# A change to a kernel

A Trainium2 kernel in Tile. Each change is traced through the code before it is run; then its result is given, and at the end why.

## The inputs

From the reference program:

~~~python
D_MODEL = 1024
BATCH = 1
SEQ = 256
DEPTH = 2
N_EVEN = (DEPTH + 1) // 2
N_ODD = DEPTH // 2
N_Q_HEADS = 8
N_KV_HEADS = 2
HEAD_DIM = 64
Q_GROUP = N_Q_HEADS // N_KV_HEADS
WINDOW = 128
ATTN_BLOCK = 128
ALIBI_MAX = 8.0
CONV_WIDTH_B = D_MODEL // 2
CONV_GROUPS_B = 8
CONV_K_B = 3
Q_DIM = N_Q_HEADS * HEAD_DIM
KV_DIM = N_KV_HEADS * HEAD_DIM
EVEN_IN = Q_DIM + 2 * KV_DIM + 3 * CONV_WIDTH_B
EVEN_MIX = Q_DIM + CONV_WIDTH_B
EVEN_SPLITS = (Q_DIM, Q_DIM + KV_DIM, Q_DIM + 2 * KV_DIM, Q_DIM + 2 * KV_DIM + CONV_WIDTH_B, Q_DIM + 2 * KV_DIM + 2 * CONV_WIDTH_B)
LRU_WIDTH = D_MODEL
LRU_HEADS = 8
LRU_HEAD_DIM = LRU_WIDTH // LRU_HEADS
CONV_K_C = 4
LRU_C = 8.0
D_FF = (D_MODEL * 7) // 2
N_EXPERTS = 8
TOP_K = 2
MOE_BLOCK = 128
NORM_EPS = 1e-6
NEG_INF = -1e30
kernel_name = 'hybrid_swa_shortconv_rglru_moe'
~~~

The reference program's inputs, by name, type and shape:

~~~text
x: float32 [1, 256, 1024]
norm_mix: float32 [2, 1024]
norm_ffn: float32 [2, 1024]
hy_w_in: float32 [1, 1024, 2304]
hy_q_gain: float32 [1, 64]
hy_k_gain: float32 [1, 64]
hy_sinks: float32 [1, 8]
hy_conv_w: float32 [1, 3, 512]
hy_w_out: float32 [1, 1024, 1024]
rg_w_in: float32 [1, 1024, 2048]
rg_conv_w: float32 [1, 4, 1024]
rg_conv_b: float32 [1, 1024]
rg_gate_a_w: float32 [1, 8, 128, 128]
rg_gate_a_b: float32 [1, 1024]
rg_gate_x_w: float32 [1, 8, 128, 128]
rg_gate_x_b: float32 [1, 1024]
rg_lambda: float32 [1, 1024]
rg_w_out: float32 [1, 1024, 1024]
ffn_w_gate: float32 [1, 1024, 3584]
ffn_w_up: float32 [1, 1024, 3584]
ffn_w_down: float32 [1, 3584, 1024]
moe_router: float32 [1, 1024, 8]
moe_w_gate: float32 [1, 8, 1024, 3584]
moe_w_up: float32 [1, 8, 1024, 3584]
moe_w_down: float32 [1, 8, 3584, 1024]
~~~

## The kernel

This version passes the check below. Lines that stand in the diff are not repeated here, as marked.

~~~python
from contextlib import ExitStack
import numpy as np
import concourse.bass as bass
import concourse.tile as tile
from concourse import mybir
from concourse.masks import make_identity
F32 = mybir.dt.float32
F32R = mybir.dt.float32r
I32 = mybir.dt.int32
U32 = mybir.dt.uint32
AF = mybir.ActivationFunctionType
OP = mybir.AluOpType
AX = mybir.AxisListType
PSUM = bass.MemoryType.PSUM
P = 128
S = 256
D = 1024
KC = D // P
DFF = 3584
NF = DFF // 512
NE = 8
# ... lines 22 to 66 stand in the diff
for _k, _c in CHUNKS:
    OFF[_k] = (_o, _c)
    _o += _c * P
NW = _o
def body(ctx, tc, x_d, w_d, prm_d, bv_d, rt_d, out_d):
# ... lines 72 to 84 stand in the diff
        return f"{s}_{uid[0]}"
    def b8(dt=F32R):
        return t8.tile([P, 2048], dt, tag="b8", name=nm("b8"))
    def b4(dt=F32):
# ... lines 89 to 124 stand in the diff
        T.matmul(o, a[0], b[1], start=False, stop=False)
        T.matmul(o, a[1], b[0], start=False, stop=last)
    def rsqrt(ss, n, inv):
        v, y, z = s16(), s16(), s16()
        v, y, z = v[:, :n], y[:, :n], z[:, :n]
        V.tensor_scalar(v, ss, inv, EPS, OP.mult, OP.add)
        V.tensor_scalar(y.bitcast(I32), v.bitcast(I32), 1, None, OP.logical_shift_right)
        V.tensor_scalar(y.bitcast(I32), y.bitcast(I32), -1, 0x5F3759DF, OP.mult, OP.add)
        V.tensor_scalar(v, v, -0.5, None, OP.mult)
        for _ in range(3):
            V.tensor_mul(z, y, y)
# ... lines 136 to 199 stand in the diff
    G.affine_select(dm, dm, pattern=[[1, S]], compare_op=OP.is_ge, fill=1e33, base=-1, channel_multiplier=-1)
    qg = cst.tile([P, HD], F32, name="qg")
# ... lines 202 to 257 stand in the diff
                T.matmul(pp[i % 2][:, (i // 2) * nk:(i // 2 + 1) * nk], qT[o:o + HD, h // 2, ts_],
                         kT[o:o + HD, kv, 0:nk], start=True, stop=True)
            for i in range(4):
                V.scalar_tensor_tensor(sc[:, i, :], dm[:, S - nk:S], -(2.0 ** -(g0 + i + 1)),
                                       pp[i % 2][:, (i // 2) * nk:(i // 2 + 1) * nk], OP.mult, OP.add)
            mx, den, es = s16(), s16(), s16()
            mx, den, es = mx[:, 0:4], den[:, 0:4], es[:, 0:4]
            V.tensor_reduce(mx, sc, AX.X, OP.max)
            V.tensor_tensor(mx, mx, sink[:, g0:g0 + 4], OP.max)
            V.tensor_sub(es, sink[:, g0:g0 + 4], mx)
            V.tensor_scalar(mx, mx, -1.0, None, OP.mult)
            A.activation(es, es, AF.Exp)
            for h in range(4):
                A.activation(sc[:, h, :], sc[:, h, :], AF.Exp, bias=mx[:, h:h + 1], accum_out=den[:, h:h + 1])
# ... lines 272 to 342 stand in the diff
    V.reciprocal(z8, z8)
    V.tensor_mul(z8, z8, u8)
    V.tensor_mul(y8, z8, z8)
    V.memset(q8, 2.0 / 19)
    for k in range(17, 0, -2):
        V.tensor_mul(q8, q8, y8)
        V.tensor_scalar(q8, q8, 2.0 / k, None, OP.add)
    V.tensor_mul(q8, q8, z8)
    V.tensor_scalar(z8, lam, -1.0, 0.0, OP.mult, OP.max)
# ... lines 352 to 369 stand in the diff
            V.tensor_scalar(xc[:, h, :], xb[:, h, :], col("cwr", n * 4 + 3), col("cb", n), OP.mult, OP.add)
            for k in (2, 1, 0):
                V.scalar_tensor_tensor(xc[:, h, 3 - k:S], xb[:, h, 0:S - 3 + k], col("cwr", n * 4 + k),
# ... lines 373 to 383 stand in the diff
                mm3(q, (gh[:, c], gl[:, c]), (xh[:, hh], xl[:, hh]), True, True)
                A.activation(o[:, hh], q, AF.Sigmoid, bias=col(bk, 4 * i + h))
        for h in range(4):
            hh = slice(h * S, (h + 1) * S)
            V.tensor_scalar(r[:, hh], r[:, hh], nsp[:, 4 * i + h:4 * i + h + 1], None, OP.mult)
        av, th = b4(), b4()
        A.activation(av, r, AF.Exp)
        A.activation(th, r, AF.Tanh)
        V.tensor_mul(r, av, av)
# ... lines 393 to 399 stand in the diff
        for h in range(4):
# ... lines 401 to 471 stand in the diff
        if base:
            rk = sm.tile([P, 2, NE], F32, tag="rk", name=nm("rk"))
            V.tensor_scalar(rk, rank, -float(base), None, OP.add)
# ... lines 475 to 489 stand in the diff
                    if on_act:
# ... lines 491 to 543 stand in the diff
                A.activation(sg, pg, AF.Sigmoid)
                V.tensor_mul(sg, pg, sg)
                V.tensor_mul(sg, pu, sg)
# ... lines 547 to 566 stand in the diff
    with tc.If(most > P):
        experts(P)
        store()
def _lay_out(i):
    f32 = np.float32
# ... lines 572 to 603 stand in the diff
    def cols(k, a):
# ... lines 605 to 621 stand in the diff
    arrays = _lay_out(inputs)
# ... lines 623 to 631 stand in the diff
~~~

## The check

Each version is built for the chip and then run in the instruction-level simulator with its race detector on. The run must end, and the outputs must be finite and agree with the reference within bounds. A version can fail by a data race, a semaphore race, a deadlock, NaN or inf, wrong values, a read of memory that it has not written, or a refusal by the build. The simulator fills memory that was never written with NaN and refuses most reads of bytes that still belong to an earlier tile. Tile gives a tile its slot at its first write; tiles of one tag take their slots in the order in which the code first writes them, while other ready work may be reordered; a deadlock over slots is found when the kernel is built.

## Change 1, to the kernel above

~~~diff
--- before.py
+++ after.py
@@ -22,45 +22,38 @@
 NH = 8
 HD = 64
 EPS = 1e-6
+N_RING = 8
+N_HL = 6
+PRIO = 150
 PRM = {}
 _n = 0
-for _k, _c in (("cwb", 12), ("cwr", 32), ("cb", 8), ("gab", 8), ("gxb", 8), ("lam", 8)):
+for _k, _c in (("nm0", 8), ("nf0", 8), ("nm1", 8), ("nf1", 8), ("cwb", 12), ("cwr", 32), ("cb", 8),
+               ("gab", 8), ("gxb", 8), ("lam", 8)):
     PRM[_k] = _n
     _n += _c
 NPRM = _n
-BV = {"nm0": 0, "nf0": 1024, "nm1": 2048, "nf1": 3072, "qg": 4096, "kg": 4160, "sink": 4224}
-NBV = 4232
+NBV = 2 * HD + NH
 def _chunks():
-    c = []
-    for i in range(2):
-        c.append((f"qkv{i}", 3072))
+    c = [(f"qkv{i}", 1536) for i in range(4)]
     for i in range(4):
-        c.append((f"cub{i}", 3072))
-    for i in range(2):
-        c.append((f"wo{i}", 4096))
+        c += [(f"cu{i}", 2048), (f"b{i}", 1024)]
+    c += [(f"wo{i}", 2048) for i in (2, 3, 0, 1)]
     for f in range(NF):
-        c.append((f"fg{f}", 4096))
-        c.append((f"fu{f}", 4096))
+        for i in range(2):
+            c += [(f"fg{f}_{i}", 2048), (f"fu{f}_{i}", 2048)]
         if f:
-            c.append((f"fd{f - 1}", 4096))
-    c.append((f"fd{NF - 1}", 4096))
-    for i in range(2):
-        c.append((f"rx{i}", 4096))
-    c.append(("rg", 2048))
-    for i in range(2):
-        c.append((f"ry{i}", 4096))
-    for i in range(2):
-        c.append((f"ro{i}", 4096))
-    prev = None
+            c += [(f"fd{f - 1}_{i}", 2048) for i in range(2)]
+    c += [(f"fd{NF - 1}_{i}", 2048) for i in range(2)]
+    c += [("rx0", 2048), ("rx1", 2048), ("rg", 2048), ("rx2", 2048), ("rx3", 2048)]
+    c += [(f"ry{i}", 2048) for i in range(4)]
+    c += [(f"ro{i}", 2048) for i in range(4)]
+    prev = []
     for e in range(NE):
         for f in range(NF):
-            c.append((f"mg{e}_{f}", 4096))
-            c.append((f"mu{e}_{f}", 4096))
-            if prev:
-                c.append(prev)
-            prev = (f"md{e}_{f}", 4096)
-    c.append(prev)
-    return c
+            c += [(f"m{m}{e}_{f}_{i}", 2048) for m in "gu" for i in range(2)]
+            c += prev
+            prev = [(f"md{e}_{f}_{i}", 2048) for i in range(2)]
+    return c + prev
 CHUNKS = _chunks()
 OFF = {}
 _o = 0
@@ -72,13 +65,13 @@
     nc = tc.nc
     V, A, T, G = nc.vector, nc.scalar, nc.tensor, nc.gpsimd
     cst = ctx.enter_context(tc.tile_pool(name="cst", bufs=1))
-    ring = ctx.enter_context(tc.tile_pool(name="ring", bufs=4))
-    hl = ctx.enter_context(tc.tile_pool(name="hl", bufs=3))
+    ring = ctx.enter_context(tc.tile_pool(name="ring", bufs=N_RING))
+    hl = ctx.enter_context(tc.tile_pool(name="hl", bufs=N_HL))
     t8 = ctx.enter_context(tc.tile_pool(name="t8", bufs=4))
     t4 = ctx.enter_context(tc.tile_pool(name="t4", bufs=8))
     t2 = ctx.enter_context(tc.tile_pool(name="t2", bufs=6))
-    sm = ctx.enter_context(tc.tile_pool(name="sm", bufs=4))
-    psp = ctx.enter_context(tc.tile_pool(name="psp", bufs=2, space=PSUM))
+    sm = ctx.enter_context(tc.tile_pool(name="sm", bufs=6))
+    psp = ctx.enter_context(tc.tile_pool(name="psp", bufs=8, space=PSUM))
     uid = [0]
     def nm(s):
         uid[0] += 1
@@ -89,36 +82,40 @@
         return t4.tile([P, 1024], dt, tag="b4", name=nm("b4"))
     def b2(dt=F32):
         return t2.tile([P, 512], dt, tag="b2", name=nm("b2"))
-    def s16(n=16, dt=F32):
-        return sm.tile([P, n], dt, tag=f"s{n}", name=nm("s"))
-    def ps(tag):
-        return psp.tile([P, 512], F32, tag=tag, name=nm("ps" + tag))
-    x_sb = cst.tile([P, 2, D], F32, name="x_sb")
-    for t in range(2):
-        nc.sync.dma_start(x_sb[:, t, :], x_d[t * P:(t + 1) * P, :])
+    def b1(dt=F32):
+        return t2.tile([P, S], dt, tag="b1", name=nm("b1"), bufs=6)
+    def s16():
+        return sm.tile([P, 16], F32, tag="s16", name=nm("s"))
+    def ps():
+        return psp.tile([P, 512], F32, tag="ps", name=nm("ps"))
+    def k3(ap, k=KC):
+        return ap.rearrange("p (k s) -> p k s", k=k)
+    x_sb = cst.tile([P, KC, S], F32, name="x_sb")
     prm = cst.tile([P, NPRM], F32, name="prm")
+    small = cst.tile([P, NBV], F32, name="small")
+    rt = cst.tile([P, KC * NE], F32, name="rt")
     nc.scalar.dma_start(prm, prm_d)
-    small = cst.tile([P, NBV - 4096], F32, name="small")
-    nc.scalar.dma_start(small, bv_d[0:1, 4096:NBV].partition_broadcast(P))
-    rt = cst.tile([P, KC * NE], F32, name="rt")
+    for i in range(4):
+        nc.sync.dma_start(x_sb[:, 2 * i:2 * i + 2, :], x_d[:, i * 512:(i + 1) * 512].rearrange("p (k s) -> p k s", k=2))
+    nc.scalar.dma_start(small, bv_d[0:1, :].partition_broadcast(P))
+    nc.scalar.dma_start(rt, rt_d)
     def col(k, i):
         return prm[:, PRM[k] + i:PRM[k] + i + 1]
     ident = cst.tile([P, P], F32, name="ident")
     make_identity(nc, ident)
-    def load_gain(k):
-        g = b4()
-        nc.scalar.dma_start(g, bv_d[0:1, BV[k]:BV[k] + D].partition_broadcast(P))
-        return g
+    ones = cst.tile([P, P], F32, name="ones")
+    G.memset(ones, 1.0)
     def load(k):
         o, n = OFF[k]
-        w = ring.tile([P, 4096], F32, tag="w", name=nm("w"))
+        w = ring.tile([P, 2048], F32, tag="w", name=nm("w"))
         nc.sync.dma_start(w[:, :n], w_d[o:o + n * P].rearrange("(p n) -> p n", p=P))
         return w
-    def split(src, n):
-        h = hl.tile([P, 2048], F32R, tag="H", name=nm("H"))
-        l = hl.tile([P, 2048], F32R, tag="L", name=nm("L"))
-        A.activation(h[:, :n], src, AF.Copy)
-        V.tensor_sub(l[:, :n], src, h[:, :n].bitcast(F32))
+    def split(src, n=1024):
+        h = hl.tile([P, 1024], F32R, tag="H", name=nm("H"))
+        l = hl.tile([P, 1024], F32R, tag="L", name=nm("L"))
+        with tc.high_priority(offset=PRIO):
+            A.activation(h[:, :n], src, AF.Copy)
+            V.tensor_sub(l[:, :n], src, h[:, :n].bitcast(F32))
         return h, l
     def mm3(o, a, b, first, last):
         T.matmul(o, a[0], b[0], start=first, stop=False)
@@ -136,64 +133,81 @@
             V.tensor_mul(z, z, v)
             V.scalar_tensor_tensor(y, z, 1.5, y, OP.add, OP.mult)
         return y
-    def norm(t, g):
-        sq, ss = b4(), s16()
-        A.activation(sq, x_sb[:, t, :], AF.Square, accum_out=ss[:, 0:1])
-        r = rsqrt(ss[:, 0:1], 1, 1.0 / D)
-        h = b4()
-        V.scalar_tensor_tensor(h, x_sb[:, t, :], r[:, 0:1], g, OP.mult, OP.mult)
-        return h
     def hl_of(src, oh, ol):
         A.activation(oh, src, AF.Copy)
         V.tensor_sub(ol, src, oh.bitcast(F32))
-    def norm_T(g):
+    def scaled(gk):
         th, tl = b8(), b8()
-        th3 = th.rearrange("p (k s) -> p k s", k=KC)
-        tl3 = tl.rearrange("p (k s) -> p k s", k=KC)
+        th, tl = k3(th), k3(tl)
+        for k in range(KC):
+            A.activation(th[:, k, :], x_sb[:, k, :], AF.Copy, scale=col(gk, k))
+            V.scalar_tensor_tensor(tl[:, k, :], x_sb[:, k, :], col(gk, k), th[:, k, :].bitcast(F32),
+                                   OP.mult, OP.subtract)
+        return th, tl
+    def norm_factor(spread=True):
+        tot = b1(F32)
+        for k in range(KC):
+            if k == 0:
+                A.activation(tot, x_sb[:, k, :], AF.Square)
+            else:
+                sq = b1(F32)
+                A.activation(sq, x_sb[:, k, :], AF.Square)
+                G.tensor_add(tot, tot, sq)
+        p = ps()
         for t in range(2):
-            h = norm(t, g)
-            for i in range(2):
-                p = ps("a")
-                for k in range(4):
-                    T.transpose(p[:, k * P:(k + 1) * P], h[:, (4 * i + k) * P:(4 * i + k + 1) * P], ident)
-                hl_of(p.rearrange("p (k s) -> p k s", k=4),
-                      th3[:, 4 * i:4 * i + 4, t * P:(t + 1) * P], tl3[:, 4 * i:4 * i + 4, t * P:(t + 1) * P])
-        return th3, tl3
+            T.matmul(p[:, t:t + 1], tot[:, t * P:(t + 1) * P], ones[:, 0:1], start=True, stop=True)
+        r = cst.tile([P, 2], F32, name=nm("r"))
+        y = rsqrt(p[:, 0:2], 2, 1.0 / D)
+        V.tensor_copy(r, y)
+        if not spread:
+            return r, None
+        dg = b1(F32)
+        p = ps()
+        for t in range(2):
+            V.tensor_scalar(dg[:, t * P:(t + 1) * P], ident, y[:, t:t + 1], None, OP.mult)
+            T.matmul(p[:, t * P:(t + 1) * P], ones, dg[:, t * P:(t + 1) * P], start=True, stop=True)
+        rs = b1(F32)
+        A.activation(rs, p[:, 0:S], AF.Copy)
+        return r, rs
+    def two(rs):
+        return rs[:, None, :].to_broadcast([P, 2, S])
     def tok(a, k, t):
         return a[0][:, k, t * P:(t + 1) * P], a[1][:, k, t * P:(t + 1) * P]
-    def accs():
-        return [[ps("y"), ps("y")], [ps("t"), ps("t")]]
-    def down(k, m, k0, acc, first, last, nk=4):
-        w = load(k)
-        pc = [split(w[:, i * 2048:(i + 1) * 2048], 2048) for i in range(2)]
-        def one(t, i):
-            h, l = pc[i // 2]
-            for c in range(2):
-                o = (i % 2) * 1024 + c * 512
-                mm3(acc[t][c], tok(m, k0 + i, t), (h[:, o:o + 512], l[:, o:o + 512]),
-                    first and i == 0, last and i == nk - 1)
+    def down(keys, m, ks, acc, first, last):
+        pc = []
+        for key in keys:
+            w = load(key)
+            for i in range(2):
+                pc.append(split(w[:, i * 1024:(i + 1) * 1024]))
+        def one(i, d):
+            h, l = pc[i]
+            c = slice(d * P, (d + 1) * P)
+            f = first and i == 0
+            z = last and i == len(pc) - 1
+            o = acc[d // 2][:, (d % 2) * S:(d % 2 + 1) * S]
+            T.matmul(o, h[:, c], m[0][:, ks[i], :], start=f and d % 2 == 0, stop=False, skip_group_check=True)
+            T.matmul(o, h[:, c], m[1][:, ks[i], :], start=False, stop=False, skip_group_check=True)
+            T.matmul(o, l[:, c], m[0][:, ks[i], :], start=False, stop=z and d % 2 == 1, skip_group_check=True)
         if last:
-            for t in range(2):
-                for i in range(nk):
-                    one(t, i)
+            for d in range(KC):
+                for i in range(len(pc)):
+                    one(i, d)
+                if d % 2:
+                    v = x_sb[:, d - 1:d + 1, :]
+                    V.tensor_add(v, k3(acc[d // 2], 2), v)
         else:
-            for i in range(nk):
-                for t in range(2):
-                    one(t, i)
-    def add_x(acc):
-        for t in range(2):
-            for c in range(2):
-                v = x_sb[:, t, c * 512:(c + 1) * 512]
-                V.tensor_add(v, acc[t][c], v)
+            for i in range(len(pc)):
+                for d in range(KC):
+                    one(i, d)
     def wide(src, hT, o, n):
-        h, l = split(src, KC * n)
         for j in range(n // P):
+            h, l = split(src[:, j * 1024:(j + 1) * 1024])
             for k in range(KC):
-                c = slice(k * n + j * P, k * n + (j + 1) * P)
+                c = slice(k * P, (k + 1) * P)
                 mm3(o[:, j * S:(j + 1) * S], (h[:, c], l[:, c]), (hT[0][:, k, :], hT[1][:, k, :]),
                     k == 0, k == KC - 1)
-    g = load_gain("nm0")
-    hT = norm_T(g)
+    hT = scaled("nm0")
+    rtok, rs = norm_factor()
     dm = cst.tile([P, S], F32, name="dm")
     G.iota(dm, pattern=[[-1, S]], base=P, channel_multiplier=1, allow_small_or_imprecise_dtypes=True)
     G.affine_select(dm, dm, pattern=[[-1, S]], compare_op=OP.is_ge, fill=1e33, base=P, channel_multiplier=1)
@@ -202,56 +216,55 @@
     V.tensor_scalar(qg, small[:, 0:HD], HD ** -0.5, None, OP.mult)
     kg = small[:, HD:2 * HD]
     sink = small[:, 2 * HD:2 * HD + NH]
-    acc = accs()
-    for c in range(2):
+    acc = [[ps(), ps()], [ps(), ps()]]
+    for c in range(4):
         w = load(f"qkv{c}")
-        for i in range(2):
-            h, l = split(w[:, i * 1536:(i + 1) * 1536], 1536)
-            for j in range(2):
-                k = c * 4 + i * 2 + j
-                for t in range(2):
-                    for q, (a, n) in enumerate(((0, 512), (512, 256))):
-                        s_ = slice(j * 768 + a, j * 768 + a + n)
-                        mm3(acc[t][q][:, :n], tok(hT, k, t), (h[:, s_], l[:, s_]), k == 0, k == KC - 1)
-    qT = b4().rearrange("p (j s) -> p j s", j=4)
-    kT = b2().rearrange("p (j s) -> p j s", j=2)
+        for j in range(2):
+            k = 2 * c + j
+            h, l = split(w[:, j * 768:(j + 1) * 768], 768)
+            for t in range(2):
+                for q, (a, n) in enumerate(((0, 512), (512, 256))):
+                    mm3(acc[t][q][:, :n], tok(hT, k, t), (h[:, a:a + n], l[:, a:a + n]), k == 0, k == KC - 1)
+    qT = k3(b4(), 4)
+    kT = k3(b2(), 2)
     vs = b2().rearrange("p (t d) -> p t d", t=4)
     mixH, mixL = b8(), b8()
-    mix = (mixH.rearrange("p (k s) -> p k s", k=KC), mixL.rearrange("p (k s) -> p k s", k=KC))
+    mix = (k3(mixH), k3(mixL))
     for t in range(2):
         ts_ = slice(t * P, (t + 1) * P)
         qp, kp = acc[t][0], acc[t][1]
+        rt1 = rtok[:, t:t + 1]
+        qn = b4()
+        A.activation(qn[:, 0:512], qp, AF.Copy, scale=rt1)
+        A.activation(qn[:, 512:640], kp[:, 0:128], AF.Copy, scale=rt1)
+        A.activation(vs[:, t, :], kp[:, 128:256], AF.Copy, scale=rt1)
         sq, ss = b4(), s16()
-        A.activation(sq[:, 0:512], qp, AF.Square)
-        A.activation(sq[:, 512:640], kp[:, 0:128], AF.Square)
+        A.activation(sq[:, 0:640], qn[:, 0:640], AF.Square)
         V.tensor_reduce(ss[:, 0:10], sq[:, 0:640].rearrange("p (h d) -> p h d", d=HD), AX.X, OP.add)
         r = rsqrt(ss[:, 0:10], 10, 1.0 / HD)
-        qn = b4()
         q3 = qn[:, 0:512].rearrange("p (h d) -> p h d", d=HD)
-        V.tensor_mul(q3, qp.rearrange("p (h d) -> p h d", d=HD), r[:, 0:8, None].to_broadcast([P, 8, HD]))
+        V.tensor_mul(q3, q3, r[:, 0:8, None].to_broadcast([P, 8, HD]))
         V.tensor_mul(q3, q3, qg[:, None, :].to_broadcast([P, 8, HD]))
-        k3 = qn[:, 512:640].rearrange("p (h d) -> p h d", d=HD)
-        V.tensor_mul(k3, kp[:, 0:128].rearrange("p (h d) -> p h d", d=HD),
-                     r[:, 8:10, None].to_broadcast([P, 2, HD]))
+        kn3 = qn[:, 512:640].rearrange("p (h d) -> p h d", d=HD)
+        V.tensor_mul(kn3, kn3, r[:, 8:10, None].to_broadcast([P, 2, HD]))
         kd = qn[:, 640:896].rearrange("p (h u d) -> p h u d", u=2, d=HD)
         for u in range(2):
-            V.tensor_mul(kd[:, :, u, :], k3, kg[:, None, :].to_broadcast([P, 2, HD]))
-        A.activation(vs[:, t, :], kp[:, 128:256], AF.Copy)
-        p = ps("a")
+            V.tensor_mul(kd[:, :, u, :], kn3, kg[:, None, :].to_broadcast([P, 2, HD]))
+        p = ps()
         for j in range(4):
             T.transpose(p[:, j * P:(j + 1) * P], qn[:, j * P:(j + 1) * P], ident)
-        V.tensor_copy(qT[:, :, ts_], p.rearrange("p (j s) -> p j s", j=4))
-        p = ps("a")
+        A.activation(qT[:, :, ts_], k3(p, 4), AF.Copy)
+        p = ps()
         for j in range(2):
             T.transpose(p[:, j * P:(j + 1) * P], qn[:, 640 + j * P:640 + (j + 1) * P], ident)
-        V.tensor_copy(kT[:, :, ts_], p[:, 0:256].rearrange("p (j s) -> p j s", j=2))
+        A.activation(kT[:, :, ts_], k3(p[:, 0:256], 2), AF.Copy)
         nk = P * (t + 1)
         per = 512 // nk
-        pv = ps("y")
+        pv = ps()
         for kv in range(2):
             g0 = kv * 4
-            sc = b4()[:, 0:4 * nk].rearrange("p (h s) -> p h s", h=4)
-            pp = [ps("a"), ps("a")]
+            sc = k3(b4()[:, 0:4 * nk], 4)
+            pp = [ps(), ps()]
             for i in range(4):
                 h = g0 + i
                 o = (h % 2) * HD
@@ -272,71 +285,70 @@
             V.tensor_add(den, den, es)
             V.reciprocal(den, den)
             for h0 in range(0, 4, per):
-                p = ps("t")
+                p = ps()
                 pT = b2()
                 for i in range(per):
                     h = h0 + i
                     V.tensor_scalar(sc[:, h, :], sc[:, h, :], den[:, h:h + 1], None, OP.mult)
                     for b in range(t + 1):
                         T.transpose(p[:, i * nk + b * P:i * nk + (b + 1) * P], sc[:, h, b * P:(b + 1) * P], ident)
-                V.tensor_copy(pT, p)
+                A.activation(pT, p, AF.Copy)
                 for i in range(per):
                     h = g0 + h0 + i
                     o = (h % 2) * HD
                     for b in range(t + 1):
                         T.matmul(pv[o:o + HD, (h // 2) * P:(h // 2 + 1) * P], vs[:, b, kv * HD:(kv + 1) * HD],
                                  pT[:, i * nk + b * P:i * nk + (b + 1) * P], start=b == 0, stop=b == t)
-        hl_of(pv.rearrange("p (k s) -> p k s", k=4), mix[0][:, 0:4, ts_], mix[1][:, 0:4, ts_])
+        hl_of(k3(pv, 4), mix[0][:, 0:4, ts_], mix[1][:, 0:4, ts_])
     for i in range(4):
-        w = load(f"cub{i}")
-        p1, p2 = ps("b"), ps("b")
-        for j, o in enumerate((p1[:, 0:S], p1[:, S:2 * S], p2[:, 0:S])):
-            wide(w[:, j * 1024:(j + 1) * 1024], hT, o, P)
-        c_sb = b2()
+        p1, p2 = ps(), ps()
+        wide(load(f"cu{i}"), hT, p1, S)
+        wide(load(f"b{i}"), hT, p2, P)
         cu = b2()
-        cv = b2()
-        A.activation(c_sb[:, 0:S], p1[:, 0:S], AF.Copy)
-        V.tensor_mul(cu[:, 0:S], p1[:, S:2 * S], c_sb[:, 0:S])
-        V.tensor_scalar(cv[:, 0:S], cu[:, 0:S], col("cwb", i * 3 + 2), None, OP.mult)
+        with tc.high_priority(offset=PRIO):
+            V.tensor_mul(k3(cu, 2), k3(p1, 2), two(rs))
+        bb = b1(F32)
+        with tc.high_priority(offset=PRIO):
+            V.tensor_mul(bb, p2[:, 0:S], rs)
+        c_, u_ = cu[:, 0:S], cu[:, S:2 * S]
+        V.tensor_mul(u_, c_, u_)
+        V.tensor_scalar(c_, u_, col("cwb", i * 3 + 2), None, OP.mult)
         for k in (1, 0):
-            V.scalar_tensor_tensor(cv[:, 2 - k:S], cu[:, 0:S - 2 + k], col("cwb", i * 3 + k), cv[:, 2 - k:S],
+            V.scalar_tensor_tensor(c_[:, 2 - k:S], u_[:, 0:S - 2 + k], col("cwb", i * 3 + k), c_[:, 2 - k:S],
                                    OP.mult, OP.add)
-        V.tensor_mul(cv[:, 0:S], p2[:, 0:S], cv[:, 0:S])
-        hl_of(cv[:, 0:S], mix[0][:, 4 + i, :], mix[1][:, 4 + i, :])
-    acc = accs()
-    for i in range(2):
-        down(f"wo{i}", mix, 4 * i, acc, i == 0, i == 1)
-    add_x(acc)
-    g = load_gain("nf0")
-    hT = norm_T(g)
-    acc = accs()
+        V.tensor_mul(c_, bb, c_)
+        hl_of(c_, mix[0][:, 4 + i, :], mix[1][:, 4 + i, :])
+    acc = [ps() for _ in range(4)]
+    down(["wo2", "wo3"], mix, [4, 5, 6, 7], acc, True, False)
+    down(["wo0", "wo1"], mix, [0, 1, 2, 3], acc, False, True)
+    hT = scaled("nf0")
+    _, rs = norm_factor()
+    acc = [ps() for _ in range(4)]
     prev = None
     for f in range(NF + 1):
         cur = None
         if f < NF:
-            wg, wu = load(f"fg{f}"), load(f"fu{f}")
             fh, fl = b4(F32R), b4(F32R)
             for i in range(2):
-                pg, pu = ps("a"), ps("b")
-                wide(wg[:, i * 2048:(i + 1) * 2048], hT, pg, S)
-                wide(wu[:, i * 2048:(i + 1) * 2048], hT, pu, S)
-                sg = b2()
-                A.activation(sg, pg, AF.Sigmoid)
-                V.tensor_mul(sg, pg, sg)
+                pg, pu = ps(), ps()
+                wide(load(f"fg{f}_{i}"), hT, pg, S)
+                wide(load(f"fu{f}_{i}"), hT, pu, S)
+                sg, gg = b2(), b2()
+                V.tensor_mul(k3(gg, 2), k3(pg, 2), two(rs))
+                A.activation(sg, gg, AF.Sigmoid)
+                V.tensor_mul(k3(gg, 2), k3(gg, 2), two(rs))
+                V.tensor_mul(sg, gg, sg)
                 V.tensor_mul(sg, pu, sg)
                 hl_of(sg, fh[:, i * 512:(i + 1) * 512], fl[:, i * 512:(i + 1) * 512])
-            cur = (fh.rearrange("p (k s) -> p k s", k=4), fl.rearrange("p (k s) -> p k s", k=4))
+            cur = (k3(fh, 4), k3(fl, 4))
         if prev:
-            down(f"fd{f - 1}", prev, 0, acc, f == 1, f == NF)
+            down([f"fd{f - 1}_{i}" for i in range(2)], prev, range(4), acc, f == 1, f == NF)
         prev = cur
-    add_x(acc)
-    g = load_gain("nm1")
-    hT = norm_T(g)
-    nc.scalar.dma_start(rt, rt_d)
+    hT = scaled("nm1")
+    _, rs = norm_factor()
     nsp = cst.tile([P, 8], F32, name="nsp")
-    u, z, z2, acc_s = s16(), s16(), s16(), s16()
     lam = prm[:, PRM["lam"]:PRM["lam"] + 8]
-    u8, z8, y8, q8 = u[:, 0:8], z[:, 0:8], z2[:, 0:8], acc_s[:, 0:8]
+    u8, z8, y8, q8 = (s16()[:, 0:8] for _ in range(4))
     V.scalar_tensor_tensor(u8, lam, -1.0, lam, OP.mult, OP.min)
     A.activation(u8, u8, AF.Exp)
     V.tensor_scalar(z8, u8, 2.0, None, OP.add)
@@ -352,18 +364,18 @@
     V.tensor_add(q8, q8, z8)
     V.tensor_scalar(nsp, q8, -8.0, None, OP.mult)
     mixH, mixL = b8(), b8()
-    mix = (mixH.rearrange("p (k s) -> p k s", k=KC), mixL.rearrange("p (k s) -> p k s", k=KC))
+    mix = (k3(mixH), k3(mixL))
     hs = []
     for i in range(2):
-        w = load(f"rx{i}")
-        xb = b4().rearrange("p (k s) -> p k s", k=4)
+        xb = k3(b4(), 4)
         for j in range(2):
-            p = ps("a")
-            wide(w[:, j * 2048:(j + 1) * 2048], hT, p, S)
-            A.activation(xb[:, 2 * j:2 * j + 2, :], p.rearrange("p (k s) -> p k s", k=2), AF.Copy)
+            p = ps()
+            wide(load(f"rx{2 * i + j}"), hT, p, S)
+            with tc.high_priority(offset=PRIO):
+                V.tensor_mul(xb[:, 2 * j:2 * j + 2, :], k3(p, 2), two(rs))
         if i == 0:
             wgt = load("rg")
-        xc = b4().rearrange("p (k s) -> p k s", k=4)
+        xc = k3(b4(), 4)
         xh, xl = b4(F32R), b4(F32R)
         for h in range(4):
             n = 4 * i + h
@@ -373,11 +385,11 @@
                                        xc[:, h, 3 - k:S], OP.mult, OP.add)
         hl_of(xc.rearrange("p k s -> p (k s)"), xh, xl)
         r, iv = b4(), b4()
-        gh, gl = split(wgt[:, i * 1024:(i + 1) * 1024], 1024)
+        gh, gl = split(wgt[:, i * 1024:(i + 1) * 1024])
         for j, (o, bk) in enumerate(((r, "gab"), (iv, "gxb"))):
             for h in range(4):
                 if h % 2 == 0:
-                    p = ps("b")
+                    p = ps()
                 c = slice(j * 512 + h * P, j * 512 + (h + 1) * P)
                 hh = slice(h * S, (h + 1) * S)
                 q = p[:, (h % 2) * S:(h % 2 + 1) * S]
@@ -393,7 +405,7 @@
         V.scalar_tensor_tensor(th, r, 1.0, th, OP.add, OP.mult)
         V.tensor_scalar(th, th, -1.0, 0.0, OP.mult, OP.max)
         A.activation(th, th, AF.Sqrt)
-        V.memset(th.rearrange("p (k s) -> p k s", k=4)[:, :, 0:1], 1.0)
+        V.memset(k3(th, 4)[:, :, 0:1], 1.0)
         V.tensor_mul(iv, iv, xc.rearrange("p k s -> p (k s)"))
         V.tensor_mul(iv, iv, th)
         hv = b4()
@@ -401,71 +413,80 @@
             hh = slice(h * S, (h + 1) * S)
             V.tensor_tensor_scan(hv[:, hh], av[:, hh], iv[:, hh], 0.0, OP.mult, OP.add)
         hs.append(hv)
-    for i in range(2):
-        w = load(f"ry{i}")
-        for j in range(2):
-            p = ps("a")
-            wide(w[:, j * 2048:(j + 1) * 2048], hT, p, S)
-            yg = b2()
-            A.activation(yg, p, AF.Gelu_apprx_tanh)
-            V.tensor_mul(yg, yg, hs[i][:, j * 512:(j + 1) * 512])
-            k0 = 4 * i + 2 * j
-            hl_of(yg.rearrange("p (k s) -> p k s", k=2), mix[0][:, k0:k0 + 2, :], mix[1][:, k0:k0 + 2, :])
-    acc = accs()
-    for i in range(2):
-        down(f"ro{i}", mix, 4 * i, acc, i == 0, i == 1)
-    add_x(acc)
-    g = load_gain("nf1")
+    for i in range(4):
+        p = ps()
+        wide(load(f"ry{i}"), hT, p, S)
+        yg = b2()
+        with tc.high_priority(offset=PRIO):
+            V.tensor_mul(k3(yg, 2), k3(p, 2), two(rs))
+        A.activation(yg, yg, AF.Gelu_apprx_tanh)
+        V.tensor_mul(yg, yg, hs[i // 2][:, (i % 2) * 512:(i % 2 + 1) * 512])
+        hl_of(k3(yg, 2), mix[0][:, 2 * i:2 * i + 2, :], mix[1][:, 2 * i:2 * i + 2, :])
+    acc = [ps() for _ in range(4)]
+    down(["ro0", "ro1"], mix, [0, 1, 2, 3], acc, True, False)
+    down(["ro2", "ro3"], mix, [4, 5, 6, 7], acc, False, True)
     iota8 = cst.tile([P, 8], F32, name="iota8")
     G.iota(iota8, pattern=[[1, 8]], base=0, channel_multiplier=0, allow_small_or_imprecise_dtypes=True)
     iota = cst.tile([P, P], F32, name="iota")
     G.iota(iota, pattern=[[1, P]], base=0, channel_multiplier=0, allow_small_or_imprecise_dtypes=True)
-    ones = cst.tile([P, P], F32, name="ones")
-    G.memset(ones, 1.0)
     tri = cst.tile([P, P], F32, name="tri")
     G.affine_select(tri, ones, pattern=[[1, P]], compare_op=OP.is_gt, fill=0.0, base=0, channel_multiplier=-1)
-    xh, xl = b8(), b8()
-    xh3, xl3 = xh.rearrange("p (t d) -> p t d", t=2), xl.rearrange("p (t d) -> p t d", t=2)
+    hx = k3(b8(F32))
+    for k in range(KC):
+        V.tensor_scalar(hx[:, k, :], x_sb[:, k, :], col("nf1", k), None, OP.mult)
+    rtok, _ = norm_factor(spread=False)
     gate = cst.tile([P, 2, NE], F32, name="gate")
     mask = cst.tile([P, 2, NE], F32, name="mask")
     rank = cst.tile([P, 2, NE], F32, name="rank")
+    p = ps()
     for t in range(2):
-        h = norm(t, g)
-        hTf = b4().rearrange("p (k s) -> p k s", k=KC)
-        for i in range(2):
-            p = ps("a")
-            for k in range(4):
-                T.transpose(p[:, k * P:(k + 1) * P], h[:, (4 * i + k) * P:(4 * i + k + 1) * P], ident)
-            A.activation(hTf[:, 4 * i:4 * i + 4, :], p.rearrange("p (k s) -> p k s", k=4), AF.Copy)
-        p = ps("b")
         for k in range(KC):
-            T.matmul(p[:, 0:NE], hTf[:, k, :], rt[:, k * NE:(k + 1) * NE], start=k == 0, stop=k == KC - 1)
-        hl_of(h, xh3[:, t, :], xl3[:, t, :])
-        lg, m8, ix, ixf, gg = s16(8), s16(8), sm.tile([P, 8], U32, tag="ix", name=nm("ix")), s16(8), s16(8)
-        V.tensor_copy(lg, p[:, 0:NE])
-        V.max(m8, lg)
-        V.max_index(ix, m8, lg)
-        V.tensor_copy(ixf, ix)
-        V.tensor_sub(gg[:, 0:1], m8[:, 0:1], m8[:, 1:2])
-        A.activation(gg[:, 2:3], gg[:, 0:1], AF.Sigmoid)
-        A.activation(gg[:, 3:4], gg[:, 0:1], AF.Sigmoid, scale=-1.0)
-        o1, o2 = s16(8), s16(8)
-        V.tensor_scalar(o1, iota8, ixf[:, 0:1], None, OP.is_equal)
-        V.tensor_scalar(o2, iota8, ixf[:, 1:2], None, OP.is_equal)
-        V.tensor_add(mask[:, t, :], o1, o2)
-        V.tensor_scalar(o1, o1, gg[:, 2:3], None, OP.mult)
-        V.scalar_tensor_tensor(gate[:, t, :], o2, gg[:, 3:4], o1, OP.mult, OP.add)
-    p = ps("b")
+            T.matmul(p[:, t * 8:(t + 1) * 8], hx[:, k, t * P:(t + 1) * P], rt[:, k * NE:(k + 1) * NE],
+                     start=k == 0, stop=k == KC - 1)
+    R2 = range(2)
+    lg, m8, ixf, gg, o1, o2 = ([s16()[:, 0:8] for _ in R2] for _ in range(6))
+    ix = [sm.tile([P, 8], U32, tag="ix", name=nm("ix")) for _ in R2]
+    for t in R2:
+        V.tensor_scalar(lg[t], p[:, t * 8:(t + 1) * 8], rtok[:, t:t + 1], None, OP.mult)
+    for t in R2:
+        V.max(m8[t], lg[t])
+    for t in R2:
+        V.max_index(ix[t], m8[t], lg[t])
+    for t in R2:
+        V.tensor_copy(ixf[t], ix[t])
+    for t in R2:
+        V.tensor_scalar(o1[t], iota8, ixf[t][:, 0:1], None, OP.is_equal)
+        V.tensor_scalar(o2[t], iota8, ixf[t][:, 1:2], None, OP.is_equal)
+    for t in R2:
+        V.tensor_add(mask[:, t, :], o1[t], o2[t])
+    p = ps()
     T.matmul(p[:, 0:8], tri, mask[:, 0, :], start=True, stop=True)
     T.matmul(p[:, 8:16], ones, mask[:, 0, :], start=True, stop=False)
     T.matmul(p[:, 8:16], tri, mask[:, 1, :], start=False, stop=True)
     T.matmul(p[:, 16:24], ones, mask[:, 0, :], start=True, stop=False)
     T.matmul(p[:, 16:24], ones, mask[:, 1, :], start=False, stop=True)
     V.tensor_copy(rank.rearrange("p t e -> p (t e)"), p[:, 0:16])
-    cm = s16(8)
+    cm = s16()[:, 0:8]
     cnt = cst.tile([P, 1], I32, name="cnt")
     V.max(cm, p[:, 16:24])
     V.tensor_copy(cnt, cm[:, 0:1])
+    for t in R2:
+        V.tensor_sub(gg[t][:, 0:1], m8[t][:, 0:1], m8[t][:, 1:2])
+        A.activation(gg[t][:, 2:3], gg[t][:, 0:1], AF.Sigmoid)
+        A.activation(gg[t][:, 3:4], gg[t][:, 0:1], AF.Sigmoid, scale=-1.0)
+        V.tensor_scalar(o1[t], o1[t], gg[t][:, 2:3], None, OP.mult)
+        V.scalar_tensor_tensor(gate[:, t, :], o2[t], gg[t][:, 3:4], o1[t], OP.mult, OP.add)
+    xh, xl = b8(), b8()
+    xh3, xl3 = xh.rearrange("p (t d) -> p t d", t=2), xl.rearrange("p (t d) -> p t d", t=2)
+    for t in R2:
+        for i in range(2):
+            p = ps()
+            for k in range(4):
+                T.transpose(p[:, k * P:(k + 1) * P], hx[:, 4 * i + k, t * P:(t + 1) * P], ident)
+            d = slice(i * 512, (i + 1) * 512)
+            A.activation(xh3[:, t, d], p, AF.Copy, scale=rtok[:, t:t + 1])
+            V.scalar_tensor_tensor(xl3[:, t, d], p, rtok[:, t:t + 1], xh3[:, t, d].bitcast(F32),
+                                   OP.mult, OP.subtract)
     def experts(base):
         sel = b8()
         sel4 = sel.rearrange("p (e t s) -> p e t s", e=NE, t=2)
@@ -475,15 +496,15 @@
         else:
             rk = rank
         def gather(e):
-            for t in range(2):
+            for t in R2:
                 V.tensor_scalar(sel4[:, e, t, :], iota, rk[:, t, e:e + 1], mask[:, t, e:e + 1],
                                 OP.is_equal, OP.mult)
             gh, gl = b4(F32R), b4(F32R)
-            for src, dst, on_act in ((xh3, gh, True), (xl3, gl, False)):
-                for i in range(2):
-                    p = ps("t")
+            for i in range(2):
+                for src, dst, on_act in ((xh3, gh, True), (xl3, gl, False)):
+                    p = ps()
                     for k in range(4):
-                        for t in range(2):
+                        for t in R2:
                             d = (4 * i + k) * P
                             T.matmul(p[:, k * P:(k + 1) * P], src[:, t, d:d + P], sel4[:, e, t, :],
                                      start=t == 0, stop=t == 1)
@@ -491,53 +512,63 @@
                         A.activation(dst[:, i * 512:(i + 1) * 512], p, AF.Copy)
                     else:
                         V.tensor_copy(dst[:, i * 512:(i + 1) * 512], p)
-            return gh.rearrange("p (k s) -> p k s", k=KC), gl.rearrange("p (k s) -> p k s", k=KC)
+            return k3(gh), k3(gl)
+        def back(e):
+            p = ps()
+            for t in R2:
+                T.transpose(p[:, t * P:(t + 1) * P], sel4[:, e, t, :].bitcast(F32), ident)
+            pt = b1(F32R)
+            A.activation(pt, p[:, 0:S], AF.Copy)
+            p = ps()
+            for t in R2:
+                T.matmul(p[:, 0:1], sel4[:, e, t, :].bitcast(F32), gate[:, t, e:e + 1], start=t == 0, stop=t == 1)
+            gs = s16()[:, 0:1]
+            V.tensor_copy(gs, p[:, 0:1])
+            return pt, gs
         def proj(k, xg, o):
-            w = load(k)
             for i in range(2):
-                h, l = split(w[:, i * 2048:(i + 1) * 2048], 2048)
-                for j in range(4):
-                    kc = 4 * i + j
-                    c = slice(j * 512, (j + 1) * 512)
-                    mm3(o, (xg[0][:, kc, :], xg[1][:, kc, :]), (h[:, c], l[:, c]), kc == 0, kc == KC - 1)
+                w = load(f"{k}_{i}")
+                for j in range(2):
+                    h, l = split(w[:, j * 1024:(j + 1) * 1024])
+                    for m in range(2):
+                        kc = 4 * i + 2 * j + m
+                        c = slice(m * 512, (m + 1) * 512)
+                        mm3(o, (xg[0][:, kc, :], xg[1][:, kc, :]), (h[:, c], l[:, c]), kc == 0, kc == KC - 1)
         def dproj(e, f, hd, y):
-            w = load(f"md{e}_{f}")
             for i in range(2):
-                h, l = split(w[:, i * 2048:(i + 1) * 2048], 2048)
+                w = load(f"md{e}_{f}_{i}")
                 for j in range(2):
+                    h, l = split(w[:, j * 1024:(j + 1) * 1024])
                     k = 2 * i + j
                     s_ = slice(k * P, (k + 1) * P)
                     for c in range(2):
-                        o = slice(j * 1024 + c * 512, j * 1024 + (c + 1) * 512)
+                        o = slice(c * 512, (c + 1) * 512)
                         mm3(y[c], (hd[0][:, s_], hd[1][:, s_]), (h[:, o], l[:, o]),
                             f == 0 and k == 0, f == NF - 1 and k == 3)
-        def combine(e, y):
-            p = ps("t")
-            for t in range(2):
-                T.transpose(p[:, t * P:(t + 1) * P], sel4[:, e, t, :].bitcast(F32), ident)
-            pt = t2.tile([P, 256], F32R, tag="pt", name=nm("pt"), bufs=2)
-            A.activation(pt, p[:, 0:256], AF.Copy)
+        def combine(y, pt, gs):
             yh, yl = b4(F32R), b4(F32R)
             for c in range(2):
-                hl_of(y[c], yh[:, c * 512:(c + 1) * 512], yl[:, c * 512:(c + 1) * 512])
-            for t in range(2):
-                for c in range(2):
-                    p = ps("t")
-                    T.matmul(p, pt[:, t * P:(t + 1) * P], yh[:, c * 512:(c + 1) * 512], start=True, stop=False)
-                    T.matmul(p, pt[:, t * P:(t + 1) * P], yl[:, c * 512:(c + 1) * 512], start=False, stop=True)
-                    v = x_sb[:, t, c * 512:(c + 1) * 512]
-                    V.scalar_tensor_tensor(v, p, gate[:, t, e:e + 1], v, OP.mult, OP.add)
+                d = slice(c * 512, (c + 1) * 512)
+                A.activation(yh[:, d], y[c], AF.Copy, scale=gs)
+                V.scalar_tensor_tensor(yl[:, d], y[c], gs, yh[:, d].bitcast(F32), OP.mult, OP.subtract)
+            for i in range(4):
+                p = ps()
+                for j in range(2):
+                    d = slice((2 * i + j) * P, (2 * i + j + 1) * P)
+                    T.matmul(p[:, j * S:(j + 1) * S], yh[:, d], pt, start=True, stop=False)
+                    T.matmul(p[:, j * S:(j + 1) * S], yl[:, d], pt, start=False, stop=True)
+                v = x_sb[:, 2 * i:2 * i + 2, :]
+                V.tensor_add(v, k3(p, 2), v)
         def finish(pv):
-            e, f, hd, y = pv
+            e, f, hd, y, bk = pv
             dproj(e, f, hd, y)
             if f == NF - 1:
-                combine(e, y)
-        prev = None
+                combine(y, *bk)
+        prev = nxt = None
         xg = gather(0)
-        y = None
         for e in range(NE):
             for f in range(NF):
-                pg, pu = ps("a"), ps("b")
+                pg, pu = ps(), ps()
                 proj(f"mg{e}_{f}", xg, pg)
                 proj(f"mu{e}_{f}", xg, pu)
                 sg = b2()
@@ -547,20 +578,23 @@
                 if prev:
                     finish(prev)
                 if f == 0:
-                    y = [ps("y"), ps("y")]
+                    y = [ps(), ps()]
+                if f == 2:
+                    bk = back(e)
                 if f == 4 and e + 1 < NE:
                     nxt = gather(e + 1)
-                p = ps("t")
+                p = ps()
                 for k in range(4):
                     T.transpose(p[:, k * P:(k + 1) * P], sg[:, k * P:(k + 1) * P], ident)
                 hh, hlo = b2(F32R), b2(F32R)
                 hl_of(p, hh, hlo)
-                prev = (e, f, (hh, hlo), y)
+                prev = (e, f, (hh, hlo), y, bk if f == NF - 1 else None)
             xg = nxt
         finish(prev)
     def store():
-        for t in range(2):
-            nc.sync.dma_start(out_d[t * P:(t + 1) * P, :], x_sb[:, t, :])
+        for i in range(4):
+            nc.sync.dma_start(out_d[:, i * 512:(i + 1) * 512].rearrange("p (k s) -> p k s", k=2),
+                              x_sb[:, 2 * i:2 * i + 2, :])
     experts(0)
     store()
     most = nc.values_load(cnt[0:1, 0:1], min_val=0, max_val=S)
@@ -572,32 +606,37 @@
     g = {k: np.asarray(v) for k, v in i.items()}
     def rows(w):
         return w.reshape(-1, P, w.shape[-1]).transpose(1, 0, 2)
-    def halves(w):
-        return w.reshape(KC, P, 2, 256).transpose(1, 2, 0, 3)
+    def columns(w):
+        return w.reshape(KC, P, -1, P).transpose(1, 2, 0, 3)
     w = np.empty(NW, f32)
     def put(k, a):
         o, n = OFF[k]
         w[o:o + n * P].reshape(P, n)[...] = np.ascontiguousarray(a).reshape(P, n)
     hy = g["hy_w_in"][0]
-    for c in range(2):
-        put(f"qkv{c}", rows(hy[c * 512:(c + 1) * 512, 0:768]))
-        put(f"wo{c}", rows(g["hy_w_out"][0][c * 512:(c + 1) * 512]))
-        put(f"ro{c}", rows(g["rg_w_out"][0][c * 512:(c + 1) * 512]))
-        put(f"ry{c}", halves(g["rg_w_in"][0][:, c * 512:(c + 1) * 512]))
-        put(f"rx{c}", halves(g["rg_w_in"][0][:, D + c * 512:D + (c + 1) * 512]))
+    for c in range(4):
+        s = slice(c * 256, (c + 1) * 256)
+        put(f"qkv{c}", rows(hy[s, 0:768]))
+        put(f"wo{c}", rows(g["hy_w_out"][0][s]))
+        put(f"ro{c}", rows(g["rg_w_out"][0][s]))
+        put(f"ry{c}", columns(g["rg_w_in"][0][:, 0:D][:, s]))
+        put(f"rx{c}", columns(g["rg_w_in"][0][:, D:2 * D][:, s]))
     gb, gc, gu = (hy[:, 768 + 512 * j:768 + 512 * (j + 1)] for j in range(3))
     for c in range(4):
         s = slice(c * P, (c + 1) * P)
-        put(f"cub{c}", np.stack([rows(m[:, s]) for m in (gc, gu, gb)], axis=1))
+        put(f"cu{c}", np.stack([rows(m[:, s]) for m in (gc, gu)], axis=1))
+        put(f"b{c}", rows(gb[:, s]))
     for f in range(NF):
-        s = slice(f * 512, (f + 1) * 512)
-        put(f"fg{f}", halves(g["ffn_w_gate"][0][:, s]))
-        put(f"fu{f}", halves(g["ffn_w_up"][0][:, s]))
-        put(f"fd{f}", rows(g["ffn_w_down"][0][s]))
-        for e in range(NE):
-            put(f"mg{e}_{f}", rows(g["moe_w_gate"][0, e][:, s]))
-            put(f"mu{e}_{f}", rows(g["moe_w_up"][0, e][:, s]))
-            put(f"md{e}_{f}", rows(g["moe_w_down"][0, e][s]))
+        for i in range(2):
+            s = slice(f * 512 + i * 256, f * 512 + (i + 1) * 256)
+            put(f"fg{f}_{i}", columns(g["ffn_w_gate"][0][:, s]))
+            put(f"fu{f}_{i}", columns(g["ffn_w_up"][0][:, s]))
+            put(f"fd{f}_{i}", rows(g["ffn_w_down"][0][s]))
+            c = slice(f * 512, (f + 1) * 512)
+            k = slice(i * 512, (i + 1) * 512)
+            for e in range(NE):
+                put(f"mg{e}_{f}_{i}", rows(g["moe_w_gate"][0, e][k, c]))
+                put(f"mu{e}_{f}_{i}", rows(g["moe_w_up"][0, e][k, c]))
+                put(f"md{e}_{f}_{i}", rows(g["moe_w_down"][0, e][s]))
     ga, gx = (g[k][0].transpose(1, 0, 2) for k in ("rg_gate_a_w", "rg_gate_x_w"))
     put("rg", np.stack([np.stack([m[:, 4 * c:4 * c + 4] for m in (ga, gx)], 1) for c in range(2)], 1))
     prm = np.empty((P, NPRM), f32)
@@ -605,17 +644,21 @@
         n = a.shape[0]
         m = a.reshape(n, -1, P).transpose(2, 1, 0).reshape(P, -1)
         prm[:, PRM[k]:PRM[k] + m.shape[1]] = m
+    for j in range(2):
+        cols(f"nm{j}", g["norm_mix"][j:j + 1])
+        cols(f"nf{j}", g["norm_ffn"][j:j + 1])
     cols("cwb", g["hy_conv_w"][0])
     cols("cwr", g["rg_conv_w"][0])
     cols("cb", g["rg_conv_b"])
     cols("gab", g["rg_gate_a_b"])
     cols("gxb", g["rg_gate_x_b"])
     cols("lam", g["rg_lambda"])
-    bv = np.concatenate([g["norm_mix"][0], g["norm_ffn"][0], g["norm_mix"][1], g["norm_ffn"][1],
-                         g["hy_q_gain"][0], g["hy_k_gain"][0], g["hy_sinks"][0]])[None]
+    bv = np.concatenate([g["hy_q_gain"][0], g["hy_k_gain"][0], g["hy_sinks"][0]])[None]
     rt = np.ascontiguousarray(rows(g["moe_router"][0])).reshape(P, KC * NE)
-    return {"x": np.ascontiguousarray(g["x"][0]), "w": w, "prm": prm,
-            "bv": np.ascontiguousarray(bv), "rt": rt}
+    x = np.ascontiguousarray(rows(g["x"][0].T)).reshape(P, KC * S)
+    return {"x": x, "w": w, "prm": prm, "bv": np.ascontiguousarray(bv), "rt": rt}
+def _out(o):
+    return np.ascontiguousarray(o.reshape(P, KC, S).transpose(2, 1, 0)).reshape(1, S, D)
 def kernel(**inputs):
     import concourse.bacc as bacc
     from concourse.bass_utils import run_bass_kernel_spmd
@@ -623,9 +666,9 @@
     nc = bacc.Bacc("TRN2", target_bir_lowering=False, num_devices=1)
     args = [nc.dram_tensor(f"in_{k}_dram", a.shape, mybir.dt.from_np(a.dtype), kind="ExternalInput").ap()
             for k, a in arrays.items()]
-    args.append(nc.dram_tensor("out_0_dram", (S, D), F32, kind="ExternalOutput").ap())
+    args.append(nc.dram_tensor("out_0_dram", (P, KC * S), F32, kind="ExternalOutput").ap())
     with tile.TileContext(nc) as tc:
         with ExitStack() as ctx:
             body(ctx, tc, *args)
     r = run_bass_kernel_spmd(nc, [{f"in_{k}_dram": a for k, a in arrays.items()}], core_ids=[0])
-    return r.results[0]["out_0_dram"].reshape(1, S, D)
+    return _out(r.results[0]["out_0_dram"])
~~~

### Trace

1. Hunks in order.
- Constants and `_chunks`: norm gains move into `prm`; `NBV` = 136; weight chunks are at most 2048 columns.
- Pools: `ring` 8 slots, `hl` 6, `sm` 6, `psp` 8 slots under the single tag "ps".
- Helpers: new `b1` (tag "b1", 6 slots), `s16` (one tag "s16"), `k3`; `x_sb` becomes `[P, KC, S]`; `ones` moves up; `split` is 1024 wide.
- New `scaled`, `norm_factor`, `two`; `down` packs two outputs per bank; `wide` splits per column block.
- qkv and attention: `acc` from `ps()`, scale `rt1`, copies moved to ScalarE.
- Conv, `wo`, FFN: `rs` applied after the matmul; `gg` added.
- LRU: `two(rs)`; `u8, z8, y8, q8` from `s16()`.
- Router: `hx`; `lg, m8, ixf, gg, o1, o2` from `s16()` for both t; gate computed after `cm`.
- Experts: new `back`, gate applied in `combine`; `store` and host layout are transposed.

2. Router, tag "s16". `s16()` is `sm.tile([P, 16], F32, tag="s16", ...)` and `sm` has `bufs=6`. The line `lg, m8, ixf, gg, o1, o2 = ([s16()[:, 0:8] for _ in R2] for _ in range(6))` makes 12 tiles of that tag. The count alone settles nothing, because a slot is taken at first write. First writes in code order: lg0, lg1, m8_0, m8_1, ixf0, ixf1, o1_0, o2_0, o1_1, o2_1, cm, gg0, gg1. `ix` has its own tag "ix".

3. Last access of each tile.
- lg[t]: `V.max_index(ix[t], m8[t], lg[t])`.
- m8[t]: `V.tensor_sub(gg[t][:, 0:1], m8[t][:, 0:1], m8[t][:, 1:2])`, after `cm`.
- ixf[t]: `V.tensor_scalar(o2[t], iota8, ixf[t][:, 1:2], None, OP.is_equal)`.
- o1[t], o2[t]: `V.scalar_tensor_tensor(gate[:, t, :], o2[t], gg[t][:, 3:4], o1[t], OP.mult, OP.add)`.
- cm: `V.tensor_copy(cnt, cm[:, 0:1])`.
- gg[t]: the same `gate` line.

4. Occupancy, with every slot released at the earliest moment. The `rsqrt` tiles v, y, z of `norm_factor(spread=False)` are done after `V.tensor_copy(r, y)`, which the lg writes depend on through `rtok`.
- lg0, lg1, m8_0, m8_1 written: 4 held.
- Both `max_index` done: lg0, lg1 free, 2 held.
- ixf0, ixf1: 4 held.
- o1_0: 5. o2_0: 6. ixf0 frees: 5.
- o1_1: 6 held, namely m8_0, m8_1, ixf1, o1_0, o2_0, o1_1.
- o2_1 needs a seventh slot.

5. Can any of the six be released before o2_1 is written? ixf1's last reader is the instruction that writes o2_1. m8_0 is released after the `tensor_sub` that first writes gg0. o1_0 and o2_0 are released after the `gate` line that reads gg0. gg0 is first written after o2_1 and cm in code order, and it needs an "s16" slot itself. m8_1 and o1_1 wait on gg1 likewise. None can be released.

6. Could reordering help? First writes of one tag keep code order, so gg0 cannot precede o2_1. Even out of order, gg0 would find all six slots held once o1_1 is written. In code order, m8_0, m8_1 and the four o tiles are six live tiles when cm and gg0 each need one more. Before the change the router used tag "s8" one t at a time, and gg was first written before o1. The cycle is certain on every schedule and is found at build.

7. Is there an earlier refusal? PSUM: 8 tiles of `[P, 512]` fp32 are 8 banks of 2 KiB, the whole 16 KiB per partition that the Trainium skill page "PSUM — Partial Sum Buffer" gives. SBUF per partition in KiB: `ring` 8×8 = 64, `hl` 2×6×4 = 48, `t8` 32, `t4` 32, "b2" 12, "b1" 6, `x_sb` 8; sum 202. Constants in bytes, unpadded: `prm` 108×4 = 432, `small` 544, `rt` 256, `ident`, `ones`, `iota`, `tri` 2048, `dm` 1024, `qg` 256, four `r` 32, `nsp` 32, `iota8` 32, `gate`, `mask`, `rank` 192, `cnt` 4: 4852. `sm`: 6×64 + 6×32 + 6×64 = 960. Total 206848 + 4852 + 960 = 212660 against about 208 KiB = 212992 from the Trainium skill page "SBUF — State Buffer". Rounding each small tile to 32 bytes adds 16 + 96 + 28 = 140, giving 212800. It fits only narrowly; allocations inside `make_identity` are not printed. A refusal is possible but does not follow.

8. New operands. `G.tensor_add(tot, tot, sq)` uses SBUF only. `rsqrt(p[:, 0:2], ...)` reads PSUM once on VectorE. `V.tensor_mul(k3(gg, 2), k3(pg, 2), two(rs))` and `V.tensor_add(v, k3(acc[d // 2], 2), v)` each have one PSUM input; `rs` is in SBUF through `A.activation(rs, p[:, 0:S], AF.Copy)`. `scale=col(gk, k)` is a `[P, 1]` SBUF column written by the `prm` DMA. The lines show no illegal operand.

9. `down` accumulation. For d = 0, i = 0 of the first call, `start=f and d % 2 == 0` is true and clears the bits of bank `acc[0]`. For d = 1 start is false, columns 256..511 have clear bits and are overwritten. This is the single-start idiom with disjoint columns on the PSUM page already cited, and matmuls complete in program order there. d = 6, 7 repeat it in `acc[3]`. `down` holds four H and four L tiles of six.

10. Other slot counts.
- "ps" in attention, t = 0: `acc[1]` holds 2 after `acc[0]` is drained, `pv` 1, `pp` 2, `p` 1: within 8. FFN: 4 `acc` plus `pg`, `pu`: 6. Experts: `y` 2, `pg`, `pu`, `p`.
- "s16" in attention: ss, v, y, z, then mx, es, den: ss frees after the first `rsqrt` line, so at most 6. LRU: 4.
- "b1": `tot` plus short-lived `sq`; `rs` plus `bb`. At most 3 are forced live.
- "b8", 4 slots: `hT` 2 and `mix` 2; the next `scaled` follows the last `down`, which ends `mix`. Router: `hx`, `xh`, `xl`, `sel` make 4.
- "b4" in attention: `qT`, `qn`, `sq`, `sc` of 8.
None of these forms a cycle.

11. First reads. `bk` is unbound at f = 0, but `bk if f == NF - 1 else None` reads it only at f = 6, after `back(e)` at f = 2. `ones` is set by `G.memset(ones, 1.0)` before `norm_factor`. `vs[:, b, ...]` is read for b ≤ t, after its write. `back` reads `sel4[:, e]`, written by `gather(e)` earlier, and `gate`, written before `experts`. FFN scaling: sigmoid(rs·g) × rs²·g × u equals silu(rs·g) × rs·u, the intended product.

12. Weighing. The "s16" cycle of steps 4 to 6 is certain: o2_1 needs a seventh slot of six, and each holder waits on o2_1 or on a later first write. It arises at build, before any simulation. The narrow SBUF margin of step 7 is only a possible refusal and ranks below. The forecast is a deadlock over slots, found by the build.

Verdict before the run: it deadlocks (chance of passing: 3 in 100).

### Result

The version deadlocked.

~~~text
DeadlockException: Deadlock detected!
Tile H_669_5203 (needed by I-5205, InstActivation from kernel.py::117) is waiting for a slot of tag 'H' of pool 'hl' (bufs=6); all of that tag's slots are held by H_654_5137, H_656_5147, H_659_5159, H_661_5169, H_664_5181, H_666_5191.
Tile s_633_5020 (needed by I-5034, InstTensorScalarPtr from kernel.py::459) is waiting for a slot of tag 's16' of pool 'sm' (bufs=6); all of that tag's slots are held by s_624_5011, s_625_5012, s_627_5014, s_630_5017, s_631_5018, s_632_5019.
Tile w_722_5409 (needed by I-5410, InstDMACopy from kernel.py::111) is waiting for a slot of tag 'w' of pool 'ring' (bufs=8); all of that tag's slots are held by w_668_5201, w_681_5240, w_686_5262, w_691_5284, w_696_5306, w_702_5332, w_707_5354, w_717_5387.
If the tiles on a line above must be live at the same time, raise bufs= for their tag or give some of them another tag.
  line 670, in kernel: with tile.TileContext(nc) as tc:
~~~

## Trying a fix

Steps 2 to 6 found it: s_633_5020 is o2_1; the six "s16" holders are m8_0, m8_1 (s_624, s_625), ixf1 (s_627), o1_0, o1_1 (s_630, s_631), o2_0 (s_632). The H and w lines are downstream. The repair raises the tag's slots, paid for by "ix" and "rk".

~~~diff
--- before.py
+++ after.py
@@ -86,5 +86,5 @@
         return t2.tile([P, S], dt, tag="b1", name=nm("b1"), bufs=6)
     def s16():
-        return sm.tile([P, 16], F32, tag="s16", name=nm("s"))
+        return sm.tile([P, 16], F32, tag="s16", name=nm("s"), bufs=12)
     def ps():
         return psp.tile([P, 512], F32, tag="ps", name=nm("ps"))
@@ -446,5 +446,5 @@
     R2 = range(2)
     lg, m8, ixf, gg, o1, o2 = ([s16()[:, 0:8] for _ in R2] for _ in range(6))
-    ix = [sm.tile([P, 8], U32, tag="ix", name=nm("ix")) for _ in R2]
+    ix = [sm.tile([P, 8], U32, tag="ix", name=nm("ix"), bufs=2) for _ in R2]
     for t in R2:
         V.tensor_scalar(lg[t], p[:, t * 8:(t + 1) * 8], rtok[:, t:t + 1], None, OP.mult)
@@ -492,5 +492,5 @@
         sel4 = sel.rearrange("p (e t s) -> p e t s", e=NE, t=2)
         if base:
-            rk = sm.tile([P, 2, NE], F32, tag="rk", name=nm("rk"))
+            rk = sm.tile([P, 2, NE], F32, tag="rk", name=nm("rk"), bufs=1)
             V.tensor_scalar(rk, rank, -float(base), None, OP.add)
         else:
~~~

At o2_1 seven "s16" tiles are live, and eight with cm and gg0, so twelve slots close the cycle. `ix` has two tiles and `rk` one. `sm` takes 768 + 64 + 64 = 896 bytes instead of 960, so the narrow SBUF total shrinks. What remains is that margin, which rests on unprinted allocations in `make_identity`, and a fault after scheduling that the deadlock hid. Steps 8 to 11 found none, so a pass is likely. Chance of passing: 85 in 100.

The patched version passed the check.

The run confirms that the deadlock is gone and that nothing behind it fails the check; the patched version was not run on a chip. The patch cures the fault for the check and keeps the whole change. It gives up the spare slots of "ix" and "rk". Those two hunks were not tested alone, so the need for them is not proven. A separate tag for the `o1` and `o2` tiles is another place to mend; it was not run, and its slots would need space too.

## Why change 1 failed

The rule comes from the check's description: a tile takes its slot at its first write, and first writes of one tag keep code order. A tile that needs a slot therefore waits for good when every holder ends only after that write or after a later first write of the tag.

The passing kernel used tag "s8" with four slots, one t at a time, with `gg` written before `o1`: `ixf`, `gg`, `o1`, `o2` make four.

On a chip. The build stops while the instructions are being ordered, so no program exists and nothing reaches a chip.

The trace in hindsight. The forecast was right, and steps 4 and 5 decided it. The sums of step 7 recount correctly: 206848 + 4852 + 960 = 212660, and 212800 after rounding, narrowly below the limit of about 208 KiB. That step rested on an approximate limit and on the unprinted `make_identity`. The message reports slots, not space, so whether the failing version's total fits is not settled. The patched version needs 64 bytes less, and it met no refusal. Its pass supports steps 8 to 11 for the check only. Step 10 left out the "b4" count in the LRU block.

To carry over. When a per-t loop is turned into stage-by-stage loops over tiles of one tag, or a tile's first write is moved later, list first writes and last uses in code order and compare the peak live count with `bufs`. An instruction's output needs its slot while its inputs of the same tag still hold theirs.
